# A change to a kernel

A Trainium2 kernel in Tile. Each change is traced through the code before it is run; then its result is given, and at the end why.

## The inputs

From the reference program:

~~~python
D_MODEL = 1024
BATCH = 1
SEQ = 256
DEPTH = 4
N_MIXERS = 3
EPS = 1e-6
D_FF = -(-8 * D_MODEL // (3 * 256)) * 256
FOURIER_GROUP = 128
N_FOURIER_GROUPS = D_MODEL // FOURIER_GROUP
S5_GROUP = 16
S5_GROUPS = D_MODEL // S5_GROUP
S5_STATE = 64
S5_DT_MIN = 1e-3
S5_DT_MAX = 1e-1
HEAD_DIM = 64
HEADS_PER_GROUP = D_MODEL // HEAD_DIM
DILATED_GROUPS = ((128, 1), (512, 4), (2048, 16))
N_ATTN_GROUPS = len(DILATED_GROUPS)
N_ATTN_HEADS = N_ATTN_GROUPS * HEADS_PER_GROUP
QKV_WIDTH = N_ATTN_GROUPS * 3 * HEADS_PER_GROUP * HEAD_DIM
ATTN_OUT = HEADS_PER_GROUP * HEAD_DIM
NUM_BUCKETS = 32
MAX_DISTANCE = 1024
N_LAYERS_A = (DEPTH + 2) // 3
N_LAYERS_B = (DEPTH + 1) // 3
N_LAYERS_C = DEPTH // 3
DEPTH_2 = 2
SSD_HEADS = 16
SSD_HEAD_DIM = 64
D_SSD = SSD_HEADS * SSD_HEAD_DIM
SSD_GROUPS = 2
SSD_STATE = 128
SSD_CONV = 4
SSD_CHUNK = 256
CONV_DIM = D_SSD + 2 * SSD_GROUPS * SSD_STATE
ATT_HEADS = 8
ATT_HEAD_DIM = 128
D_ATT = ATT_HEADS * ATT_HEAD_DIM
IDX_HEADS = 8
def setup_inputs(seed=0):
    out = dict(first_inputs(seed))
    for name, value in second_inputs(seed + 1).items():
        if name != "x":
            out[name + "_2"] = value
    return out
def setup_inputs(seed=0):
    import zlib
    import numpy as np
    out = dict(_drawn_inputs(seed))
    spreads = {}
    factors = {'s5_lambda_re': 34.821,
     'attn_q_gain': 4.033,
     'attn_k_gain': 4.183,
     'norm_ffn1_2': 5.644,
     'norm_mix_2': 2.824,
     'conv_b_2': 11.276,
     'ssd_norm_2': 19.682,
     'norm_ffn2_2': 7.997,
     'final_norm_2': 8.055,
     'd_skip_2': 8.0}
    for name, (base, spread) in spreads.items():
        noise = np.random.default_rng([zlib.crc32(name.encode()), seed]).standard_normal(out[name].shape)
        drawn = base * np.exp(spread * noise) if base else spread * noise
        out[name] = jnp.asarray(drawn.astype(out[name].dtype))
    for name, factor in factors.items():
        out[name] = (out[name] * factor).astype(out[name].dtype)
    return out
~~~

## The kernel

This version passes the check below. Parts that the changes do not touch are left out, as marked.

~~~python
import math
from contextlib import ExitStack
import numpy as np
import concourse.bass as bass
import concourse.tile as tile
from concourse import mybir
from concourse._compat import with_exitstack
F32 = mybir.dt.float32
F32R = mybir.dt.float32r
I32 = mybir.dt.int32
AF = mybir.ActivationFunctionType
OP = mybir.AluOpType
AX = mybir.AxisListType
P = 128
T = 256
D = 1024
NT = T // P
KC = D // P
FF = 2816
EPS = 1e-6
SLAB = 1024
RATE = 2.6
TOPK = 3
HEADS = 2
DSA = 1
STEPS = 6
XN = 4
RAWB = 4
SPB = 4
# ... lines 30 to 36 stand in the diff
CT = 4
CU = 2
QT = 5
IK = 3
OB = 0
OS = 2
OR = 6
QD = 7
AE = 4
ISM = 1000
EA = 11
UNITS = (None, 0, 1, 2, None, 3)
ATTN_OUT = ((0, 0), (0, 1), (0, 2), (1, 0), (1, 1), (0, 3), (1, 2), (1, 3))
MIX_ORDER = tuple("qi bc x0 z0 x1 z1 q0 k0 v0 q1 k1 v1".split())
MIX_OUT = tuple(c for g in (0, 4, 2, 6) for k in (g, g + 1) for c in (2 * k, 2 * k + 1))
class Task:
    def __init__(self, fn, delay):
        self.fn, self.left, self.done = fn, delay, False
    def cancel(self):
        self.fn = lambda: None
class Sched:
    def __init__(self):
        self.tasks = []
    def defer(self, fn, delay):
        t = Task(fn, delay)
        self.tasks.append(t)
        return t
    def pace(self, fns, every, wait=0):
        return [self.defer(f, wait + every * (i + 1)) for i, f in enumerate(fns)]
    def pipeline(self, n, stages, every, wait=0):
        def step(s):
            def f():
                for fn, lag in sorted(stages, key=lambda x: -x[1]):
                    if 0 <= s - lag < n:
                        fn(s - lag)
            return f
        return self.pace([step(s) for s in range(n + stages[-1][1])], every, wait)
    def join(self, n, fn, delay):
        left = [n]
        def arrive():
            left[0] -= 1
            if left[0] == 0:
                self.defer(fn, delay)
        return arrive
    def _run(self, t):
        self.tasks.remove(t)
        t.fn()
        t.done = True
    def tick(self):
        for t in list(self.tasks):
            t.left -= 1
        for t in sorted(self.tasks, key=lambda t: t.left):
            if t.left <= 0 and not t.done:
                self._run(t)
    def _next(self):
        return min(self.tasks, key=lambda t: t.left)
    def require(self, task):
        while not task.done:
            self._run(self._next())
    def require_in(self, tasks, k):
        while k in tasks and tasks[k] is None:
            self._run(self._next())
        if k in tasks:
            self.require(tasks[k])
    def flush(self):
        while self.tasks:
            self._run(self._next())
class Weights:
    def __init__(self, nc, pool, raw_bufs, split_bufs, ahead):
        self.nc, self.pool = nc, pool
        self.raw_bufs, self.split_bufs, self.ahead = raw_bufs, split_bufs, ahead
        self.specs, self.raw, self.ready = [], {}, {}
        self.n_dma = self.n_split = self.n_used = 0
        self.on_split = None
    def add(self, ap):
        self.specs.append(ap)
    def _dma(self):
        i = self.n_dma
        ap = self.specs[i]
        w = ap.shape[1]
# ... lines 117 to 120 left out
    def _split(self):
# ... lines 122 to 124 left out
        r = self.raw.pop(i)
# ... lines 126 to 128 left out
        self.nc.scalar.activation(hi[:, :w], r, AF.Copy)
# ... lines 130 to 145 left out
    def take(self):
# ... lines 147 to 151 left out
        return self.ready.pop(i)
# ... lines 153 to 156 left out
def tile_two_blocks(ctx: ExitStack, tc: tile.TileContext, A, out, upto=None, taps=None):
# ... lines 158 to 162 left out
    small = ctx.enter_context(tc.tile_pool(name="small", bufs=4))
# ... lines 164 to 167 left out
    S = Sched()
    W = Weights(nc, wpool, RAWB, SPB, SPB - 2)
    def big(dt, name):
        return arena.tile([P, 2048], dt, tag="A", name=name)
    def tmp(dt=F32, name="tmp", n=512):
        return temps.tile([P, n], dt, tag="B", name=name, bufs=BB) if n == 512 else \
            temps.tile([P, n], dt, tag=f"B{n}", name=name, bufs=4)
    def acc():
        return accp.tile([P, 512], F32, tag="acc", name="acc")
    def aux():
        return auxp.tile([P, 512], F32, tag="aux", name="aux")
# ... lines 179 to 240 left out
    def product(ps, lhs, rhs, start, stop):
        nc.tensor.matmul(ps, lhs.hi, rhs.hi, start=start, stop=False, skip_group_check=True)
        nc.tensor.matmul(ps, lhs.hi, rhs.lo, start=False, stop=False, skip_group_check=True)
        nc.tensor.matmul(ps, lhs.lo, rhs.hi, start=False, stop=stop, skip_group_check=True)
# ... lines 245 to 260 left out
    class Normed:
# ... lines 262 to 277 left out
        def squares(self, h):
            for t in range(NT):
                j = tmp(name="sq")
# ... lines 281 to 294 left out
        def transposes(self, h):
            if self.hi is None:
                self.hi, self.lo = big(F32R, "xhi"), big(F32R, "xlo")
            for kk in range(2):
                ps = aux()
# ... lines 300 to 305 left out
                for u in range(2):
                    kc = h * 4 + kk * 2 + u
                    s = slice(kc * T, (kc + 1) * T)
                    parts.append((self.hi[:, s], self.lo[:, s], ps[:, u * T:(u + 1) * T],
                                  gains[:, self.col * KC + kc:self.col * KC + kc + 1]))
                for hi, _, p, g in parts:
                    nc.scalar.activation(hi, p, AF.Copy, scale=g)
                for hi, lo, p, g in parts:
                    nc.vector.scalar_tensor_tensor(lo, p, g, hi.bitcast(F32), OP.mult, OP.subtract)
        def chunk(self, kc, t):
            S.require(self.tasks[kc // 4])
            s = slice(kc * T + t * P, kc * T + (t + 1) * P)
            return Pair(self.hi[:, s], self.lo[:, s])
        def chunk_by_parity(self, kc, t):
            S.require(self.tasks[kc // 4])
            s = slice(kc * T + 1 - t, (kc + 1) * T, 2)
            return Pair(self.hi[:, s], self.lo[:, s])
    def slab_step(pss, src, k0, slab, first, last):
        hi, lo = slab
        order = [(kk, t) for kk in range(2) for t in range(NT)]
        for i, (kk, t) in enumerate(sorted(order, key=lambda v: v[1]) if last else order):
            rhs = Pair(hi[:, kk * 512:(kk + 1) * 512], lo[:, kk * 512:(kk + 1) * 512])
            product(pss[t], src(k0 + kk, t), rhs, first and kk == 0, last and kk == 1)
            if i % 2 == 1:
                S.tick()
    def in_proj(xn, nblk, evict, src=None, after_head=None, bank=lambda b: acc()):
        head = {}
        for b, s in order_in(nblk):
            if b not in head:
                head[b] = [bank(b) for _ in range(NT)]
            slab_step(head[b], src(b) if src else xn.chunk, 2 * s, W.take(), s == 0, s == 3)
            if s == 3:
                evict(b, head.pop(b))
                if b == 1 and after_head is not None:
                    after_head()
    def out_proj(src, nk, scale, xn, order=None):
        n, ps = nk // 2, {}
        for h, s in order or [(h, s) for h in range(2) for s in range(n)]:
            if s == 0:
                ps[h] = [acc() for _ in range(NT)]
            slab_step(ps[h], src, 2 * s, W.take(), s == 0, s == n - 1)
# ... lines 347 to 351 left out
    class Chunks:
        def __init__(self, n):
            self.tiles = [(big(F32R, "yhi"), big(F32R, "ylo")) for _ in range(-(-n // 8))]
            self.tasks = {}
        def parts(self, k, n=1):
            hi, lo = self.tiles[k // 8]
            s = slice(k % 8 * T, (k % 8 + n) * T)
            return Pair(hi[:, s], lo[:, s])
        def put(self, k, n, ps):
            p = self.parts(k, n)
            nc.scalar.activation(p.hi, ps, AF.Copy)
            nc.vector.tensor_tensor(p.lo, ps, p.hi.bitcast(F32), OP.subtract)
        def __call__(self, k, t):
            S.require_in(self.tasks, k)
            hi, lo = self.tiles[k // 8]
            s = slice(k % 8 * T + t * P, k % 8 * T + (t + 1) * P)
            return Pair(hi[:, s], lo[:, s])
    def ffn(xn, scale, nxt):
        hT = Chunks(22)
        waiting = []
        def trans(blocks):
            pts = []
            for b, hb in blocks:
                pt = aux()
# ... lines 376 to 382 left out
        def evict(b, ps):
            hb = tmp(name="hb")
            for t in range(NT):
                s = tmp(name="silu", n=256)
# ... lines 387 to 391 left out
            if b % 2 == 1 or b == 10:
# ... lines 393 to 395 left out
                for c, _ in blocks:
# ... lines 397 to 399 left out
    def fourier(xn, nxt):
# ... lines 401 to 407 left out
        for q in range(4):
            pss = [(aux if q == 2 else acc)() for _ in range(NT)]
# ... lines 410 to 414 left out
            for t in range(NT):
                if q == 0:
                    ys[t] = Pair(big(F32R, "yfhi"), big(F32R, "yflo"))
                hi, lo = ys[t].hi[:, q * 512:(q + 1) * 512], ys[t].lo[:, q * 512:(q + 1) * 512]
                r = xn.rstd[:, t:t + 1]
                nc.scalar.activation(hi, pss[t], AF.Copy, scale=r)
# ... lines 421 to 424 left out
        for q in range(4):
            ps = acc()
            for u in range(2):
                g = 2 * q + u
                for i, (t, c) in enumerate(((t, c) for t in range(NT) for c in range(2))):
                    s = slice(g * 256 + c * P, g * 256 + (c + 1) * P)
                    m = slice((t * 2 + c) * 256, (t * 2 + c + 1) * 256)
# ... lines 432 to 438 left out
    def bias_vectors():
        rb = tmp(name="rb")
        nc.gpsimd.dma_start(rb[:33, :48], A["rel_bias"])
        vec = dram.tile([16, 1024], F32, name="vec")
        oh = [tmp(name="hot") for _ in range(2)]
        for j in range(2):
            nc.gpsimd.dma_start(oh[j][:33], A["bucket_hot"][:, j * 512:(j + 1) * 512])
        def sums(j):
            ps = aux()
            if j == 0:
                nc.tensor.matmul(ps[:16], rb[:33, :16], oh[0][:33], start=True, stop=True)
            else:
                for g in (1, 2):
                    c = slice((g - 1) * 256, g * 256)
                    nc.tensor.matmul(ps[:16, c], rb[:33, 16 * g:16 * g + 16], oh[1][:33, c],
                                     start=True, stop=True)
            row = tmp(name="row")
# ... lines 456 to 463 left out
    def attention(xn, nxt):
# ... lines 465 to 473 left out
        def permuted_rstd():
            ps = aux()
            for t in range(NT):
                for h in range(2):
                    nc.tensor.matmul(ps[64 * h:64 * h + 64, t:t + 1], ident[:, 1 - t::2], xn.rstd[:, h:h + 1],
                                     start=t == 0, stop=True, skip_group_check=True, tile_position=(0, 64 * h))
# ... lines 480 to 482 left out
        def qk_tile(u, g):
            if g == 0:
                qk[u, 0] = big(F32, "qk01")
            elif g == 2 and (u, 1) not in qk:
                qk[u, 1] = big(F32, "qk2")
            return qk[u, g // 2][:, g % 2 * 1024:(g % 2 + 1) * 1024]
        def v_tile(half, g):
            if g == 0:
                vt[half] = big(F32, "v01")
            elif g == 2 and (2 * half, 1) not in qk:
                qk[2 * half, 1] = big(F32, "qk2")
            t = vt[half][:, g * 1024:(g + 1) * 1024] if g < 2 else qk[2 * half, 1][:, 1024:2048]
            return t.rearrange("p (t c) -> p t c", t=NT)
        def evict(b, ps):
            half, u, g = unit_block(b)
            if u is None:
# ... lines 499 to 501 left out
                for t in range(NT):
                    r = xn.rstd[:, t:t + 1] if g == 0 else rk[:, t:t + 1]
                    nc.scalar.activation(v[:, t], ps[t], AF.Copy, scale=r)
# ... lines 505 to 508 left out
            js, qn = [tmp(name="qsq") for _ in range(NT)], []
# ... lines 510 to 530 left out
            dst = qk_tile(u, g)
            def trans():
                for w in range(2):
                    pt = aux()
# ... lines 535 to 538 left out
                    for j in range(2):
                        o = dst[:, w * 512 + j * T:w * 512 + (j + 1) * T]
# ... lines 541 to 547 left out
                        nc.scalar.activation(o, i, AF.Copy, scale=gq[:, w * 3 + g:w * 3 + g + 1])
# ... lines 549 to 551 left out
        def load_bias(j):
            bias[j] = big(F32, "bias")
# ... lines 554 to 558 left out
        def scores(u, hp, t):
            if t == 1 and hp == 0:
                load_bias(u * 2 + 1)
            pss = [aux(), aux()]
# ... lines 563 to 566 left out
            for g, kt, n in order:
                for e in range(2):
                    m = qk[u, g // 2][64 * e:64 * e + 64, g % 2 * 1024:(g % 2 + 1) * 1024]
                    at = 512 + hp * T + kt * P * (n == 128)
                    nc.tensor.matmul(pss[e][:, col:col + n], m[:, hp * T + t * P:hp * T + (t + 1) * P],
                                     m[:, at:at + n], start=True, stop=True)
                col += n
            state[u, hp, t] = pss, [tmp(name="sc") for _ in range(2)], \
                [small.tile([P, 4], F32, tag="st", name="st", bufs=10) for _ in range(2)]
# ... lines 576 to 579 left out
        def exps(u, hp, t):
            for _, s, st in zip(*state[u, hp, t]):
                nc.scalar.activation(s, s, AF.Exp, scale=-1.0, bias=st[:, 0:1], accum_out=st[:, 2:3])
        def divide(u, hp, t):
            for _, s, st in zip(*state[u, hp, t]):
                nc.vector.reciprocal(st[:, 3:4], st[:, 2:3])
            for _, s, st in zip(*state[u, hp, t]):
                nc.gpsimd.tensor_scalar(s, s, st[:, 3:4], None, OP.mult)
        def probs(u, hp, t):
            pts = []
            for s in state[u, hp, t][1]:
                pt = aux()
# ... lines 592 to 595 left out
        def evict_probs(u, hp, t):
            pTs = []
            for pt in state[u, hp, t]:
                pTs.append(tmp(name="pT"))
                nc.scalar.activation(pTs[-1], pt, AF.Copy)
            state[u, hp, t] = pTs
        def values(u, hp, t):
# ... lines 603 to 605 left out
            po = aux()
            for j, (g, kt) in enumerate(keys):
                for e, pT in enumerate(state[u, hp, t]):
                    c = u % 2 * 256 + (2 * hp + e) * 64
                    nc.tensor.matmul(po[64 * e:64 * e + 64, :P], v_tile_of(u // 2, g)[:, kt, c:c + 64],
                                     pT[:, j * P:(j + 1) * P], start=j == 0, stop=j == 3,
                                     skip_group_check=True, tile_position=(0, 64 * e))
            state[u, hp, t] = po
        def put(u, hp, t):
            p, po = oT.parts(2 * u + hp), state.pop((u, hp, t))[:, :P]
            nc.scalar.activation(backwards(p.hi)[:, t], po, AF.Copy)
# ... lines 617 to 635 left out
        def src(b):
# ... lines 637 to 640 left out
        in_proj(xn, 18, evict, src)
# ... lines 642 to 684 left out
    def transposed(src, widths=128):
        ps = aux()
        for j, v in enumerate(src):
            nc.tensor.transpose(ps[:, j * P:(j + 1) * P], v, ident)
        return ps
    def mixer(xn, nxt, li):
        yT = Chunks(16)
        rows = small.tile([P, 48], F32, tag="rows", name="rows", bufs=2)
        nc.gpsimd.dma_start(rows, bass.AP(tensor=A["ssd_rows"].tensor, offset=A["ssd_rows"].offset + li * 48,
# ... lines 694 to 696 left out
        V = {}
# ... lines 698 to 704 left out
        def small_block():
            hi, lo = W.take()
            ps = aux()
            for kc in range(KC):
                S.require(xn.tasks[kc // 4])
                s = slice(kc * 88, (kc + 1) * 88)
# ... lines 711 to 713 left out
            raw = tmp(name="smallT", n=256)
            nc.vector.tensor_copy(raw[:88], ps[:88, :T])
            def natural():
                pt = aux()
# ... lines 718 to 720 left out
            def index_key(pt):
                n = small.tile([P, NT, 88], F32, tag="nat", name="nat", bufs=2)
                kk = tmp(name="kidx", n=256)
# ... lines 724 to 736 left out
        def index_keys():
            ps = transposed([V["kk"][:, t * P:(t + 1) * P] for t in range(NT)])
            kT = tmp(name="kiT", n=256)
            nc.scalar.activation(kT, ps[:, :T], AF.Copy)
# ... lines 741 to 743 left out
        def index_queries(ps):
            q = []
            for t in range(NT):
                v = tmp(name="qi")
                nc.scalar.activation(v, ps[t], AF.Copy, scale=xn.rstd[:, t:t + 1])
                rope(v.rearrange("p (h e) -> p h e", h=8), t, 16, 8)
                q.append(v)
            V["qiT"] = big(F32, "qiT")
            def trans():
                for j in range(2):
                    pt = transposed([q[t][:, (2 * j + u) * P:(2 * j + u + 1) * P]
                                     for u in range(2) for t in range(NT)])
                    nc.scalar.activation(V["qiT"][:, j * 512:(j + 1) * 512], pt, AF.Copy)
            S.defer(trans, 3)
        def index_scores(t, h0):
            n = (t + 1) * P
            per = 512 // n
            if h0 == 0:
                V["sc", t] = tmp(name="iscore", n=256)
            sc = V["sc", t]
            wi = V["wi"]
            banks = [aux(), aux()]
# ... lines 766 to 771 left out
            rs = [tmp(name="relu") for _ in range(2)]
# ... lines 773 to 798 left out
        def key_masks():
            for t in range(NT):
                n = (t + 1) * P
                sc = V.pop(("sc", t))
# ... lines 803 to 807 left out
        def conv_block(b, ps):
            nat = []
            for t in range(NT):
                v = tmp(name="xbc")
                nc.scalar.activation(v, ps[t], AF.Copy, scale=xn.rstd[:, t:t + 1])
                nat.append(v)
            def trans(j):
                pt = transposed([nat[t][:, (2 * j + u) * P:(2 * j + u + 1) * P]
                                 for u in range(2) for t in range(NT)])
                i = tmp(name="xbcT")
                nc.scalar.activation(i, pt, AF.Copy)
                c = tmp(name="conv")
# ... lines 820 to 832 left out
            def gated(j, c):
# ... lines 834 to 836 left out
                else:
                    if j == 0:
                        V["bc"] = big(F32, "bc")
# ... lines 840 to 844 left out
        def x_natural(ch, c):
            if "x" not in V:
                V["x"] = big(F32, "xnat")
            pt = transposed([c[:, u * T + t * P:u * T + (t + 1) * P] for t in range(NT) for u in range(2)])
            nc.scalar.activation(V["x"].rearrange("p (t c) -> p t c", t=NT)[:, :, ch * P:(ch + 2) * P],
                                 pt.rearrange("p (t c) -> p t c", t=NT), AF.Copy)
            if ch % 4 == 2:
                heads_ready()
        def gate(b, ps):
            if "z" not in V:
                V["z"] = big(F32, "z")
# ... lines 856 to 860 left out
        def steps():
# ... lines 862 to 864 left out
            def decay():
                nc.vector.tensor_tensor(v, d, rows[:, None, :16].to_broadcast([P, NT, 16]), OP.add)
                nc.vector.scalar_tensor_tensor(e, v, -1.0, v, OP.mult, OP.min)
                nc.scalar.activation(e, e, AF.Exp)
                nc.scalar.activation(ea, rows[:, 16:32], AF.Exp)
# ... lines 870 to 886 left out
            def sums():
                V["cs_ps"] = ps = aux()
# ... lines 889 to 892 left out
            def keep():
                V["cs"] = small.tile([P, 32], F32, tag="cs", name="cs", bufs=2)
                nc.vector.tensor_copy(V["cs"], V.pop("cs_ps")[:, :32])
            def turn():
                V["cs_ps"] = ps = aux()
                for t in range(NT):
                    nc.tensor.transpose(ps[:16, t * P:(t + 1) * P], V["cs"][:, t * 16:(t + 1) * 16], ident)
            def spread():
                r = tmp(name="csT", n=256)
                nc.vector.tensor_copy(r[:16], V.pop("cs_ps")[:16, :T])
                dr = dram.tile([16, T], F32, name="cs_d", tag="cs_d", bufs=2)
                nc.gpsimd.dma_start(dr, r[:16])
                for g in range(2):
                    V["csb", g] = big(F32, "csb")
# ... lines 907 to 909 left out
            for fn, at in ((decay, 2), (ratio, 4), (lambda: series((15, 13, 11, 9)), 6), (softplus, 8), (sums, 12),
                           (keep, 14), (turn, 16), (spread, 18)):
                S.defer(fn, STEPS + at)
        def similar():
            bc = V["bc"]
            banks = [aux() for _ in range(2)]
# ... lines 916 to 930 left out
        def heads(g):
            e, po = {}, {}
            keys = ((slice(0, T), slice(0, T)), (slice(T, T + P), slice(P, T)))
            def fade(h):
                csb = V["csb", h // 8][:, h % 8 * T:(h % 8 + 1) * T]
                e[h] = tmp(name="seg")
# ... lines 937 to 940 left out
            def weigh(h):
                for k, (o, _) in enumerate(keys):
                    nc.vector.scalar_tensor_tensor(e[h][:, o], e[h][:, o], V["dt"][:, k, h:h + 1],
                                                   V["cb", h // 8][:, o], OP.mult, OP.mult)
            def mix(h):
                m = e.pop(h)
                po[h] = ps = aux()
# ... lines 948 to 951 left out
            def collect(h):
                y, v = (V[n].rearrange("p (t c) -> p t c", t=NT)[:, :, h * 64:(h + 1) * 64] for n in ("y", "x"))
                nc.vector.scalar_tensor_tensor(y, v, rows[:, 32 + h:33 + h],
                                               po.pop(h)[:, :128].rearrange("p (t c) -> p t c", t=NT),
                                               OP.mult, OP.add)
            if "y" not in V:
                V["y"] = big(F32, "y")
# ... lines 959 to 964 left out
        def normalize(g):
            s = slice(g * 512, (g + 1) * 512)
# ... lines 967 to 972 left out
            def squares():
                for t in range(NT):
                    j = tmp(name="ysq")
# ... lines 976 to 980 left out
            def apply():
                for t in range(NT):
                    y = V["y"][:, t * D + g * 512:t * D + (g + 1) * 512]
                    nc.scalar.activation(y, y, AF.Copy, scale=st["r"][:, t:t + 1])
# ... lines 985 to 989 left out
        def ssd_chunks(j):
            pt = transposed([V["y"][:, t * D + (2 * j + u) * P:t * D + (2 * j + u + 1) * P]
                             for u in range(2) for t in range(NT)])
            for u in range(2):
# ... lines 994 to 997 left out
                nc.scalar.activation(p.hi, i, AF.Copy, scale=g)
                nc.vector.scalar_tensor_tensor(p.lo, i, g, p.hi.bitcast(F32), OP.mult, OP.subtract)
        def qk_block(u, w, ps):
            nat = []
            for t in range(NT):
                v = tmp(name="qnat")
                nc.scalar.activation(v, ps[t], AF.Copy, scale=xn.rstd[:, t:t + 1])
                rope(v.rearrange("p (h e) -> p h e", h=4), t, 0, 16)
                nat.append(v)
            if w == 0:
                V["qk", u] = big(F32, "dqk")
            dst = V["qk", u][:, w * 1024:(w + 1) * 1024]
            def trans():
                for j in range(2):
                    pt = transposed([nat[t][:, (2 * j + k) * P:(2 * j + k + 1) * P]
                                     for k in range(2) for t in range(NT)])
                    nc.scalar.activation(dst[:, j * 512:(j + 1) * 512], pt, AF.Copy)
            return S.defer(trans, QT)
        def v_block(u, ps):
            if u == 0:
                V["v"] = big(F32, "dv")
            for t in range(NT):
                nc.scalar.activation(V["v"][:, u * 1024 + t * 512:u * 1024 + (t + 1) * 512], ps[t], AF.Copy,
# ... lines 1021 to 1023 left out
            cols = ((0, slice(0, P)), (1, slice(P, 3 * P)))
            def scores(h):
                sc[h] = ps, s, st = aux(), tmp(name="dsc"), small.tile([P, 8], F32, tag="dst", name="dst", bufs=6)
# ... lines 1027 to 1045 left out
            def probs(h):
                s = sc.pop(h)[1]
                po[h] = transposed([s[:, j * P:(j + 1) * P] for j in range(3)])
            def evict_probs(h):
                pt, po[h] = po[h], tmp(name="dpT")
                nc.scalar.activation(po[h][:, :384], pt[:, :384], AF.Copy)
            def values(h):
                pT = po[h]
                po[h] = ps = aux()
# ... lines 1055 to 1058 left out
            def put(h):
                yT.put(8 + u * 4 + h, 1, po.pop(h)[:, :T])
# ... lines 1061 to 1079 left out
    class S5:
        def __init__(self):
# ... lines 1082 to 1091 left out
            self.wb, self.ct = {}, {}
            self.plan()
        def run(self, n):
            self.credit += n
            while self.jobs and self.credit > 0:
                f, cost = self.jobs.pop(0)
                f()
                self.credit -= cost
        def plan(self):
# ... lines 1101 to 1103 left out
            def load():
                R["p"] = big(F32, "s5p")
# ... lines 1106 to 1108 left out
            def load_bc():
                R["b"], self.c = big(F32, "s5b"), big(F32, "s5c")
# ... lines 1111 to 1115 left out
            def sm(name):
                k = {"q": "zr", "n": "zi", "t2": "t"}.get(name, name)
                at = 1408 + 64 * slots.setdefault(k, len(slots))
                R[name] = R["p"][:, at:at + 64]
# ... lines 1120 to 1157 left out
            def tables():
                p = R["pk"]
                self.pbc = big(F32, "s5pbc")
# ... lines 1161 to 1163 left out
                for r in range(2):
                    nc.scalar.activation(pb[:64, r], p[:64, r, :, 7::-1], AF.Copy)
                    nc.scalar.activation(pb[64:, r], p[64:, r, :, 0:8], AF.Copy)
                    nc.scalar.activation(pc[:64, r], p[:64, r, :, 1:9], AF.Copy)
                    nc.scalar.activation(pc[64:, r], p[64:, r, :, 8:0:-1], AF.Copy)
# ... lines 1169 to 1192 left out
            def bbar(h):
                def f():
                    if h == 0:
                        self.bb = big(F32, "s5bb")
                    s = slice(32 * h, 32 * h + 32)
# ... lines 1198 to 1200 left out
                    cmul([o[:, r, s] for r in range(2)], [b[:, r, s] for r in range(2)], f_,
                         tmp(name="s5t").rearrange("p (g k) -> p g k", k=16))
# ... lines 1203 to 1206 left out
            job(lambda: nc.scalar.activation(c()[:, 1], c()[:, 1], AF.Copy, scale=-1.0), 0)
            def sums(side, part):
                def f():
                    if "sum" not in R:
                        R["sum"] = big(F32, "s5sum")
                    x, y = (self.c, R["pc"]) if side == "c" else (self.bb, R["pb"])
                    if part == 0:
# ... lines 1214 to 1219 left out
            def product_jobs(side, m):
                s = slice(4 * m, 4 * m + 4)
# ... lines 1222 to 1224 left out
                def first():
                    y = R["pc"] if side == "c" else R["pb"]
                    st["t"] = tmp(name="s5pr")
# ... lines 1228 to 1246 left out
            def set_c(m):
                def begin():
                    if m == 0:
                        cur["s"] = big(F32, "s5set")
# ... lines 1251 to 1258 left out
            def set_b(i, m):
                def begin():
                    if i == 0:
                        S.require(done[15])
                        cur["wbo"] = big(F32, "s5wb")
                    elif i >= 2:
                        S.require(turned[i - 2])
                def turn():
                    k, half = m // 2, slice(m % 2 * 1024, (m % 2 + 1) * 1024)
                    if k == KEEP[0] and m % 2 == 0:
                        self.wb[k] = cur["wbo"]
                    elif k in KEEP and m % 2 == 0:
                        self.wb[k] = big(F32, "wb")
                    o = self.wb.get(k, cur["wbo"])[:, half]
                    b = parts_of(m)
                    for h in range(2):
                        ps = transposed([b[:, 2 * h + u, r] for u in range(2) for r in range(2)])
                        nc.scalar.activation(o[:, h * 512:(h + 1) * 512], ps, AF.Copy)
# ... lines 1277 to 1292 left out
        def load_wb(self, k):
            self.wb[k] = big(F32, "wb")
            nc.sync.dma_start(self.wb[k], self.wb_d[k])
        def load_ct(self, k, tile=None):
            self.ct[k] = big(F32, "ct") if tile is None else tile
            nc.sync.dma_start(self.ct[k], self.ct_d[k])
        def taps(self, m, ct):
            fwd, bwd = aux(), aux()
            c = self.c.rearrange("p (r g k) -> p r g k", r=2, g=64)
            bb = self.bb.rearrange("p (r g k) -> p r g k", r=2, g=64)
            ct = ct.rearrange("p (q r k) -> p q r k", q=4, r=2)
            def step(ps, at, r, q, lo, hi, rhs):
                g = 4 * m + q
                n = 16 if q == 3 else 32
                lhs = bb[:, r, g:g + n // 16].rearrange("p g k -> p (g k)")
                nc.tensor.matmul(ps[32 * q:32 * q + n, at:at + rhs.shape[1]], lhs[lo:hi], rhs,
                                 start=r == 0 and at == 0, stop=r == 1, skip_group_check=True,
                                 tile_position=(lo, 32 * q))
# ... lines 1311 to 1313 left out
            for r in range(2):
                for q in range(4):
                    step(bwd, 0, r, q, 64, 128, ct[64:, q, r, 16:])
                    step(fwd, 16, r, q, 0, 64, ct[:64, q, r, :112])
            nc.tensor.matmul(fwd[:112, :16], ident[:, :112], self.skip[:, m * 16:(m + 1) * 16],
                             start=False, stop=True, skip_group_check=True)
            if m % 2 == 0:
                self.kt = tmp(name="taps")
            o = self.kt[:112, m % 2 * 240:(m % 2 + 1) * 240]
            nc.scalar.activation(o[:, :112], bwd[:112, :112], AF.Copy)
            nc.scalar.activation(o[:, 112:], fwd[:112, :P], AF.Copy)
# ... lines 1325 to 1330 left out
            kd = self.kd.rearrange("m (q k) x -> k (m q) x", q=4)
            nc.sync.dma_start(self.local_d[i][16 * j:16 * j + 16].rearrange("k (g x) -> k g x", g=16),
                              kd[:16, 16 * i:16 * i + 16, (7 - j) * 16:(7 - j) * 16 + 128])
        def load_local(self, i):
            t = big(F32, "local")
            nc.sync.dma_start(t, self.local_d[i])
            return t
        def first_half(self, xn):
            def begin():
                self.run(1000)
                self.U = big(F32, "U")
            fs = [f for both in zip(*[self.turn_in(xn, 0, e) for e in range(2)]) for f in both]
            def end():
                self.gather(0)
                for k in (3, 4, 5):
                    self.load_wb(k)
            self.early = S.pace([begin] + fs + [end], 1, EA)[-1]
        def turn_in(self, xn, h, e):
            st = {}
            k2 = 2 * h + e
            def flip():
                st["pt"] = transposed([x[:, t, (2 * k2 + u) * P:(2 * k2 + u + 1) * P]
                                       for u in range(2) for t in range(NT)])
            def gain():
                st["h"], st["q"] = tmp(name="hT"), tmp(name="hq")
                for u in range(2):
                    kc = 2 * k2 + u
                    gcol = gains[:, xn.col * KC + kc:xn.col * KC + kc + 1]
                    nc.scalar.activation(st["h"][:, u * T:(u + 1) * T].rearrange("p (j c) -> p j c", j=8),
                                         st["pt"][:, u * T:(u + 1) * T].rearrange("p (c j) -> p j c", j=8),
                                         AF.Copy, scale=gcol)
            def blocks():
                for u in range(2):
                    s = slice(u * T, (u + 1) * T)
                    nc.vector.transpose(st["q"][:, s].rearrange("p (s j k) -> p j s k", s=2, j=8), st["h"][:, s])
            def spread():
                if e == 0:
                    self.banks = [(acc if h else aux)() for _ in range(4)]
                for m in range(4):
                    for q in range(4):
                        nc.tensor.transpose(self.banks[q][:, (4 * e + m) * 32:(4 * e + m + 1) * 32],
                                            st["q"][32 * q:32 * q + 32, m * P:(m + 1) * P],
                                            ident[32 * q:32 * q + 32, 32 * q:32 * q + 32])
            return flip, gain, blocks, spread
        def gather(self, h):
            for q in range(4):
                o = self.U.rearrange("p (q h x) -> p q h x", q=4, h=2)[:, q, h]
                if h == 0:
                    nc.scalar.activation(o, self.banks[q][:, :256], AF.Copy)
                else:
                    by_m = lambda v: v.rearrange("p (m c) -> p m c", c=32)
                    nc.vector.tensor_tensor(by_m(o), by_m(self.banks[q][:, :256]),
                                            self.rows[:, None, :].to_broadcast([P, 8, 32]), OP.mult)
        def mix(self, xn, nxt):
            self.run(1000)
            S.require(self.last)
            S.require(self.early)
            second = [self.turn_in(xn, 1, e) for e in range(2)]
            for k in range(2):
                for f in second:
                    f[k]()
            r = xn.rstd
            pick = small.tile([P, 32], F32, tag="s5pick", name="s5pick", bufs=1)
            for t in range(NT):
                nc.vector.tensor_scalar(pick[:, t * 16:(t + 1) * 16], self.sel[:, 128:144], r[:, t:t + 1], None, OP.mult)
            ps = acc()
            nc.tensor.matmul(ps[:, :32], self.sel[:, :P], pick, start=True, stop=True)
            self.rows = small.tile([P, 32], F32, tag="s5rows", name="s5rows", bufs=1)
            nc.vector.tensor_copy(self.rows, ps[:, :32])
            U = self.U
            for q in range(4):
                o = U[:, q * 512:q * 512 + 256].rearrange("p (m c) -> p m c", c=32)
                nc.vector.tensor_tensor(o, o, self.rows[:, None, :].to_broadcast([P, 8, 32]), OP.mult)
            for f in second:
                f[2]()
            for _ in range(2):
                W.split_ahead()
            for k in range(8):
                if k not in self.wb:
                    self.load_wb(k)
# ... lines 1411 to 1498 stand in the diff
            for i, f in enumerate(first):
                f()
                if i >= ISC and i % ISM:
# ... lines 1502 to 1509 stand in the diff
                if i >= OB and i % OS == 0:
                    next(between, lambda: None)()
            for f in between:
# ... lines 1513 to 1520 stand in the diff
            rest = S.defer(rest, OR)
            for k in range(4, 8):
                oT.tasks[k] = rest
            def evict(b, ps):
                for t in range(NT):
                    sg = tmp(name="sg", n=256)
                    nc.scalar.activation(sg, ps[t][:, 256:], AF.Sigmoid)
                    nc.vector.tensor_tensor(sg, ps[t][:, :256], sg, OP.mult)
                    xv = x[:, t, b * 256:(b + 1) * 256]
                    nc.vector.tensor_tensor(xv, xv, sg, OP.add)
                if b % 2 == 1:
                    nxt.half_ready(b // 2)
            in_proj(xn, 4, evict, src=lambda b: oT, bank=lambda b: (aux if b == 1 else acc)())
        def outputs(self, b, ps, oT):
            yT, gl = tmp(name="y"), tmp(name="gelu")
            def gelu():
                for u in range(2):
                    nc.scalar.activation(gl[:, u * T:(u + 1) * T].rearrange("p (c j) -> p j c", j=8),
                                         yT[:, u * T:(u + 1) * T].rearrange("p (j c) -> p j c", j=8),
                                         AF.Gelu_apprx_tanh)
            return lambda: nc.vector.transpose(yT, ps), gelu, lambda: oT.put(2 * b, 2, gl)
    kinds = [k for k, _ in layers]
    shared = {}
    def rope_setup():
        shared["rope"] = rope_tables()
        shared["tri"] = consts.tile([P, T], F32, name="tri")
        nc.gpsimd.dma_start(shared["tri"], A["tri"])
        shared["causal"] = consts.tile([P, P], F32, name="causal")
        nc.gpsimd.dma_start(shared["causal"], A["causal"])
    bias_task = S.defer(bias_vectors, 200) if "attention" in kinds else None
    rope_task = S.defer(rope_setup, 120) if "mix" in kinds else None
    norms = []
    for kind, i in layers:
        norms.append(Normed(i + {"ffn": 4, "ffn1": 8, "mix": 10, "ffn2": 12}.get(kind, 0)))
    s5 = S5() if any(k == "s5" for k, _ in layers) else None
    for n, (kind, i) in enumerate(layers):
        if kind == "s5":
            norms[n].only_scale = True
            norms[n].on_half = lambda h, xn=norms[n]: h == 0 and s5.first_half(xn)
            if n:
                s5.run(1)
                S.defer(lambda: setattr(W, "on_split", lambda: s5.run(RATE)), 6)
            else:
                s5.run(1000)
                S.require(s5.last)
    for h in range(2):
        norms[0].half_ready(h)
    if kinds[0] == "fourier":
        norms[0].squares(0)
        norms[0].squared[0].cancel()
        S.require(norms[0].tasks[0])
    last = Normed(0)
    last.only_scale = True
    final = {}
    def final_gain():
        final["g"] = big(F32, "gf")[:, :D]
        nc.sync.dma_start(final["g"], bass.AP(tensor=A["final_norm"].tensor, offset=A["final_norm"].offset,
                                              ap=[[0, P], [1, D]]))
        final["y"] = big(F32, "yout").rearrange("p (t d) -> p t d", t=NT)
    def times_gain(h):
        if h == 0:
            final_gain()
            for t in range(NT):
                nc.vector.tensor_tensor(final["y"][:, t, :512], x[:, t, :512], final["g"][:, :512], OP.mult)
    last.on_half = times_gain
    norms.append(last)
    for n, (kind, i) in enumerate(layers):
        nxt = norms[n + 1]
        if kind == "fourier":
            fourier(norms[n], nxt)
        elif kind == "attention":
            attention(norms[n], nxt)
        elif kind == "s5":
            W.on_split = None
            s5.mix(norms[n], nxt)
        elif kind == "mix":
            mixer(norms[n], nxt, i)
        else:
            ffn(norms[n], 1.0 if kind == "ffn" else 0.5, nxt)
        if taps is not None and (kind, i) in taps:
# ... lines 1601 to 1603 left out
    for t in range(NT):
        for h, eng in enumerate((nc.scalar, nc.sync)):
            c = slice(h * 512, (h + 1) * 512)
            o = final["y"][:, t, c]
            if h == 0:
                nc.scalar.activation(o, o, AF.Copy, scale=r[:, t:t + 1])
# ... lines 1610 to 1737 left out
~~~

## The check

Each version is built for the chip and then run in the instruction-level simulator with its race detector on. The run must end, and the outputs must be finite and agree with the reference within bounds. A version can fail by a data race, a semaphore race, a deadlock, NaN or inf, wrong values, a read of memory that it has not written, or a refusal by the build. The simulator fills memory that was never written with NaN and refuses most reads of bytes that still belong to an earlier tile. Tile gives a tile its slot at its first write; tiles of one tag take their slots in the order in which the code first writes them, while other ready work may be reordered; a deadlock over slots is found when the kernel is built.

## Change 1, to the kernel above

~~~diff
--- before.py
+++ after.py
@@ -30,7 +30,7 @@
 BB = 12
 AR = 13
 GD = 3
-ISC = 45
+ISC = 30
 DS = (0, 1, 2, 3, 4, 4, 5, 5)
 IP = 5
 TW = 14
@@ -1411,88 +1411,85 @@
             def u_of(m, q):
                 return U[:, q * 512 + m * 32:q * 512 + (m + 1) * 32]
             es = [big(F32, "es") for _ in range(2)]
+            for e in es:
+                nc.gpsimd.memset(e[:, :64], 0.0)
             ends = {}
             def chunk_ends(k):
-                ps = aux()
+                ends[k] = ps = aux()
                 for u in range(2):
-                    for q in range(4):
-                        m = 2 * k + u
-                        nc.tensor.matmul(ps[32 * q:32 * q + 32, u * 256:(u + 1) * 256], u_of(m, q),
-                                         self.wb[k][:, u * 1024 + q * 256:u * 1024 + (q + 1) * 256],
-                                         start=u == 0, stop=True, skip_group_check=True, tile_position=(0, 32 * q))
-                ends[k] = tmp(name="ends")
-                nc.scalar.activation(ends[k], ps, AF.Copy)
+                    for r in range(2):
+                        for q in range(4):
+                            for d in range(2):
+                                at = u * 1024 + q * 256 + r * P + 64 * d
+                                o = (r * 8 + u * 4 + q) * 32
+                                nc.tensor.matmul(ps[64 * d:64 * d + 64, o:o + 32], self.wb[k][:, at:at + 64],
+                                                 u_of(2 * k + u, q)[:, ::1 - 2 * d], start=True, stop=True,
+                                                 skip_group_check=True, tile_position=(0, 64 * d))
             def place(k):
-                e = ends.pop(k)
-                ps = transposed([e[:, u * 256 + r * P:u * 256 + (r + 1) * P] for r in range(2) for u in range(2)])
-                src = ps.rearrange("p (r g c) -> p r g c", r=2, g=8)
-                dst = es[k // 4].rearrange("p (c r g) -> p r g c", r=2, g=32)[:, :, k % 4 * 8:k % 4 * 8 + 8]
-                if k < 4:
-                    nc.vector.tensor_copy(dst[:64], src[:64])
+                src = ends.pop(k).rearrange("p (r g c) -> p r g c", r=2, g=8)[:, :, :, :31]
+                dst = es[k // 4].rearrange("p (c r g) -> p r g c", r=2, g=32)[:, :, k % 4 * 8:k % 4 * 8 + 8, 1:]
+                if k in (2, 3):
+                    nc.vector.tensor_copy(dst, src)
                 else:
-                    nc.scalar.activation(dst[:64], src[:64], AF.Copy)
-                nc.scalar.activation(dst[64:], src[64:, :, :, ::-1], AF.Copy)
+                    nc.scalar.activation(dst, src, AF.Copy)
             for k in range(2):
                 chunk_ends(k)
-            for k in range(2, 4):
-                place(k - 2)
-                chunk_ends(k)
-            for k in range(2, 4):
                 place(k)
             for f in second:
                 f[3]()
             self.gather(1)
-            for k in range(4, 8):
+            for k in range(2, 8):
                 chunk_ends(k)
-                if k >= 5:
-                    place(k - 1)
-            place(7)
-            H = [big(F32, "H") for _ in range(2)]
-            for r in range(2):
-                h = H[r].rearrange("p (g c) -> p g c", g=64)
-                nc.gpsimd.memset(h[:64, :, 0:1], 0.0)
-                nc.gpsimd.memset(h[64:, :, 31:32], 0.0)
+                place(k)
             def scan_ops(w):
                 a8 = self.a8[:, :, 32 * w:32 * w + 32].rearrange("p (k r) g -> p k r g", k=2)
                 t = small.tile([P, 2, 2, 32], F32, tag=f"s5t{w}", name="s5t", bufs=1)
                 swapped = bass.AP(tensor=t.tensor, offset=t[:, 1, 1:2].offset, ap=[t.ap[0], [-32, 2], [1, 32]])
                 e = es[w].rearrange("p (c r g) -> p c r g", r=2, g=32)
-                for c in range(1, 31):
+                for c in range(2, 32):
                     yield lambda: nc.vector.tensor_tensor(t, a8, e[:, c - 1, None].to_broadcast([P, 2, 2, 32]), OP.mult)
                     yield lambda: nc.vector.tensor_tensor(e[:, c], e[:, c], t[:, 0], OP.add)
                     def last():
                         nc.vector.tensor_tensor(e[:, c], e[:, c], swapped, OP.add)
-                        if c in (11, 23, 30):
-                            states(w, c - 11 if c < 30 else 24, c + 1)
+                        if c in (12, 24, 31):
+                            turn_back(w, {12: 0, 24: 13, 31: 25}[c], c + 1)
                     yield last
-            def states(w, c0, c1):
-                src = es[w].rearrange("p (c r g) -> p r g c", r=2, g=32)
-                gs = slice(32 * w, 32 * w + 32)
-                for r in range(2):
-                    h = H[r].rearrange("p (g c) -> p g c", g=64)
-                    nc.scalar.activation(h[:64, gs, c0 + 1:c1 + 1], src[:64, r, :, c0:c1], AF.Copy)
-                    nc.scalar.activation(h[64:, gs, 31 - c1:31 - c0], src[64:, r, :, c0:c1][:, :, ::-1], AF.Copy)
+            def turn_back(w, c0, c1):
+                if w not in H:
+                    H[w] = big(F32, "H")
+                src = es[w].rearrange("p (c r g) -> p r g c", r=2, g=32)[64:, :, :, c0:c1]
+                dst = H[w].rearrange("p (r g c) -> p r g c", r=2, g=32)[64:, :, :, 32 - c1:32 - c0]
+                nc.scalar.activation(dst, src[:, :, :, ::-1], AF.Copy)
+            H = {}
             ybank = [acc() for _ in range(4)]
-            def part(k, i, local=None):
+            def outputs_of(k, s, q):
+                return ybank[k // 2][32 * q:32 * q + 32, k % 2 * 256:(k % 2 + 1) * 256].rearrange(
+                    "p (j s k) -> p j s k", j=8, s=2)[:, :, s]
+            def within(k, local):
                 for s in range(2):
                     m = 2 * k + s
                     for q in range(4):
-                        o = ybank[k // 2][32 * q:32 * q + 32, k % 2 * 256:(k % 2 + 1) * 256].rearrange(
-                            "p (j s k) -> p j s k", j=8, s=2)[:, :, s]
-                        g = 4 * m + q
-                        if i == 0:
-                            lhs, rhs = u_of(m, q), local[:, m % 4 * 512 + q * P:m % 4 * 512 + (q + 1) * P]
-                        else:
-                            lhs = H[i - 1][:, g * 32:(g + 1) * 32]
-                            at = s * 1024 + q * 256 + (i - 1) * P
-                            rhs = self.ct[k][:, at:at + P]
-                        nc.tensor.matmul(o, lhs, rhs, start=i == 0 and s == 0 and k % 2 == 0, stop=i == 2,
+                        nc.tensor.matmul(outputs_of(k, s, q), u_of(m, q),
+                                         local[:, m % 4 * 512 + q * P:m % 4 * 512 + (q + 1) * P],
+                                         start=s == 0 and k % 2 == 0, stop=False,
                                          skip_group_check=True, tile_position=(0, 32 * q))
+            def entering(k):
+                h = (es[k // 4].rearrange("p (c r g) -> p r g c", r=2, g=32),
+                     H[k // 4].rearrange("p (r g c) -> p r g c", r=2, g=32))
+                for d in range(2):
+                    rows = slice(64 * d, 64 * d + 64)
+                    for r in range(2):
+                        for s in range(2):
+                            for q in range(4):
+                                at = s * 1024 + q * 256 + r * P
+                                nc.tensor.matmul(outputs_of(k, s, q), h[d][rows, r, k % 4 * 8 + 4 * s + q],
+                                                 self.ct[k][rows, at:at + P], start=False, stop=d == 1 and r == 1,
+                                                 skip_group_check=True, tile_position=(64 * d, 32 * q))
             local = [self.load_local(i) for i in range(4)]
             for k in range(4):
                 self.load_ct(k)
             for k in range(8):
-                part(k, 0, local[k // 2])
+                within(k, local[k // 2])
             for k in range(4, 8):
                 self.load_ct(k, local[k - 4])
             first, second = scan_ops(0), scan_ops(1)
@@ -1502,8 +1499,7 @@
                     next(second)()
             oT = Chunks(8)
             for k in range(4):
-                for i in (1, 2):
-                    part(k, i)
+                entering(k)
             between = iter([f for b in range(2) for f in self.outputs(b, ybank[b], oT)])
             for i, f in enumerate(second):
                 f()
@@ -1513,8 +1509,7 @@
                 f()
             def rest():
                 for k in range(4, 8):
-                    for i in (1, 2):
-                        part(k, i)
+                    entering(k)
                 fs = [self.outputs(b, ybank[b], oT) for b in (2, 3)]
                 for f in [f for both in zip(*fs) for f in both]:
                     f()
~~~

### Trace

1. Hunks in order.
- `ISC` 45 → 30: the second scan starts interleaving earlier on VectorE.
- `es`: GpSimd memset of columns 0..63 (c = 0 in layout `(c r g)`).
- `chunk_ends`: operands swapped; `wb` becomes stationary, `u_of(...)` becomes moving with step `1 - 2*d`; output stays in an `aux` bank; the `ends` tmp and the transposes go.
- `place`: one PSUM→SBUF copy of c 0..30 into `es` c 1..31; calls reordered.
- The two `H` tiles with memsets go; `scan_ops` runs c = 2..31; `states` becomes `turn_back`, which writes only `H[w][64:]`.
- `part` splits into `within` and `entering`; `entering` uses 64-row tiles at `(64*d, 32*q)` into `ybank`.
- Last two hunks: `entering(k)` replaces `part(k, 1)`, `part(k, 2)`.

2. `chunk_ends` shapes. The stationary `wb[k][:, at:at+64]` is [128, 64], so the output has 64 partitions, matching `ps[64*d:64*d+64]` and column tile `64*d`. The moving operand is [128, 32]. `o = (r*8 + u*4 + q)*32` runs from 0 to (8+4+3)*32 = 480, ending at 512: one bank. `at` peaks at 1024+768+128+64 = 1984, ending at 2048. Every matmul has `start=True`, each region is written once, and clearing the bits leaves data. All use K = 128, so only column tiles differ.

3. Is the reversed moving operand legal? For d = 1 it reads 32 elements with step −1 inside `u_of`. The Trainium skill does not say whether a moving operand may step backwards. This stays an open risk of refusal at build, not shown by the printed lines.

4. Values of the ends. Old: `U^T wb` gave [c, (r, state)], transposed to [state, c], with the backward half reversed in c. New: `wb^T U` gives [state, c] directly, with d = 1 reversed. The group index `u*4+q` agrees with old `g=8` ordering (u, then q from the partition quadrant). Same numbers.

5. `place` and coverage of `es`. `src` takes c 0..30, `dst` c 1..31, shapes [128, 2, 8, 31] both. k%4 = 0..3 covers g 0..31. The memset covers c = 0, 64 columns. All 2048 columns are written before the scan reads them. One PSUM input per copy; VectorE and ScalarE may read PSUM, GpSimd touches SBUF only.

6. Source of `U` for each k. `u_of(m, q)` spans `q*512 + m*32`; m < 8 (k < 4) is the h = 0 half, m ≥ 8 is written by `gather(1)`. `chunk_ends(4..7)` still come after `self.gather(1)`. k = 2, 3 moved later and read the h = 0 half, already scaled.

7. Scan. New `e[c]` holds old `e[c-1]`. c = 2 computes e[2] += a·e[1], old c = 1; c = 31 is old c = 30. Trip count 30, 90 yields, as before. The lambdas read `c` before the generator resumes, as each is run on receipt. Old forward `H[c+1] = e_old[c]`, `H[0] = 0`; this equals new `es[c]`.

8. `turn_back` ranges: c = 12 gives 0..12, c = 24 gives 13..24, c = 31 gives 25..31. Destinations are 19..31, 7..18, 0..6, so `H[j] = es[31-j]`. Old: `h[j] = e_old[30-j] = es[31-j]`, and `h[31] = 0 = es[0]`. All 32 columns are written for partitions 64..127; `entering` reads `H` only with d = 1, rows 64..127. No unwritten bytes are read.

9. `ISC` = 30: the loop advances `second` for i = 30..89, 60 steps, below 90, so no exhaustion. `turn_back(0)` first fires at i = 32, `turn_back(1)` at i = 62, so `H[0]` precedes `H[1]`. `H[1]` is complete before `rest`, since the remaining 30 steps run first.

10. Slots of tag A (`AR = 13`, its use is left out). `H` is now first written after `local` and `ct[0..3]` instead of before them. The count of `H` tiles stays two, and old `H` was alive during the same span. In addition `es[w]` now lives until `entering`: `es[1]` overlaps `oT` (hi, lo). At `oT`'s first write: alive are `es[1]`, `H[1]`, `ct[4..7]`, possibly `U` already released after `within`, plus `oT` two. `es[0]`, `H[0]`, `ct[0..3]` release after `entering(0..3)`. At the peak, `H[1]`'s first write: 2 `es` + 2 `H` + 8 ct/local = 12, the same set as the old code mid-scan. No new shortage appears in the printed lines.

11. Operands of `entering`. The d = 0 stationary is `es` [64, 32] with step 64 elements; d = 1 is contiguous. Group `k%4*8 + 4*s + q` equals old `g = 4*m+q` modulo 32. `ct[k][rows, at:at+P]` starts at the same partition as the stationary and the row tile. Summing d = 0 and d = 1 reproduces the old K = 128 contraction. Bits: `within` opens each quadrant once with k%2 == 0, s == 0, and the rest have `start=False`, as before.

12. Do two row tiles meet in one bank? Run `entering(0)`: 16 matmuls with d = 0 at tiles (0, 32q) write `ybank[0]`; the next 16 with d = 1 at tiles (64, 32q) write `outputs_of(0, s, q)`, the same bank, quadrants and columns. The last d = 0 matmul (r = 1, s = 1, q = 3) is directly followed by the first d = 1 (q = 0); the same quadrant q = 3 comes four instructions later, q = 0 four after its last d = 0 write. Then `entering(1)` returns to row tile 0 in the same `ybank[0]`.

13. What orders them? The Trainium skill, "TensorE: Matmul & The Clock Gate", states that matmuls start and end in program order but that those in distinct row groups run concurrently, starting a few nanoseconds apart. The Trainium skill, "PSUM — Partial Sum Buffer", states that different row tiles may not access one bank at once, that software must synchronise them, and that such writes raise the collision error. Tile gives two TensorE instructions queue order only. No semaphore or other engine's access stands between d = 0 and d = 1.

14. Contrast with printed code: `taps` puts row 64 into `bwd` and row 0 into `fwd`; `scores` uses `pss[e]`; `spread` uses `banks[q]`. Each row tile there has its own bank. `entering` is the first place that breaks this, and on every k.

15. Weighing. Values, coverage and slots close. The backward-step moving operand (step 3) would be met first, at build, but it is only possible. The row-tile writes into one `ybank` bank (steps 12, 13) are unordered on every schedule, first in `entering(0)`. The forecast is a PSUM bank conflict reported as a data race.

Verdict before the run: it fails with a data race (chance of passing: 27 in 100).

### Result

The version failed with a data race.

~~~text
PsumBankConflict: PSUM bank conflict (core 0): PE WRITE(acc_3442) and the earlier PE WRITE(acc_3442) both use PSUM bank 3, partitions 0-31, and nothing orders them: the earlier instruction is PE instruction #2050 and engine PE is only synchronized with PE instructions through #1973. PSUM collision: two Tensor Engine matmuls from different row tiles (stationary operands at SBUF partitions 0 and 64, tiling mode 64x32) write the same PSUM bank quadrant (partitions 0-31 and 0-31) without ordering. The PE array runs different row tiles of one tiling mode concurrently; on trn2 this is NRT error 1004 (PSUM_COLLISION) at 4 or more fp32 columns per matmul and silently wrong sums at 1-2 columns.
Prior Instruction I-3702 :  PE Matmult out=[dt.float32@acc_3442_set+16:[[512, 32], [32, 8], [1, 16]]] in=[dt.float32@ct_3454_set+1152:[[2048, 64], [1, 128]], dt.float32@es_3126_set+36:[[2048, 64], [64, 32]]] start_tensor_calc=False stop_tensor_calc=False tile_size=(64, 32) tile_position=(0, 0) 
Current Instruction I-3706 :  PE Matmult wait:S[Activation_49]>=254 out=[dt.float32@acc_3442_set:[[512, 32], [32, 8], [1, 16]]] in=[dt.float32@ct_3454_set+131072:[[2048, 64], [1, 128]], dt.float32@H_3567_set+131072:[[2048, 64], [1, 32]]] start_tensor_calc=False stop_tensor_calc=False tile_size=(64, 32) tile_position=(64, 0) 
~~~

## Trying a fix

Steps 12 and 13 found this fault. In `entering(0)`, I-3702 is d = 0, r = 1, s = 1, q = 0 (`es` offset 36); I-3706 is d = 1, r = 0, s = 0, q = 0 (`H`, partition 64). Both write bank 3, partitions 0-31, and PE is synchronised only through #1973.

~~~diff
--- before.py
+++ after.py
@@ -1458,7 +1458,8 @@
                 if w not in H:
                     H[w] = big(F32, "H")
-                src = es[w].rearrange("p (c r g) -> p r g c", r=2, g=32)[64:, :, :, c0:c1]
-                dst = H[w].rearrange("p (r g c) -> p r g c", r=2, g=32)[64:, :, :, 32 - c1:32 - c0]
-                nc.scalar.activation(dst, src[:, :, :, ::-1], AF.Copy)
+                src = es[w].rearrange("p (c r g) -> p r g c", r=2, g=32)[:, :, :, c0:c1]
+                dst = H[w].rearrange("p (r g c) -> p r g c", r=2, g=32)
+                nc.scalar.activation(dst[:64, :, :, c0:c1], src[:64], AF.Copy)
+                nc.scalar.activation(dst[64:, :, :, 32 - c1:32 - c0], src[64:, :, :, ::-1], AF.Copy)
             H = {}
             ybank = [acc() for _ in range(4)]
@@ -1475,15 +1476,12 @@
                                          skip_group_check=True, tile_position=(0, 32 * q))
             def entering(k):
-                h = (es[k // 4].rearrange("p (c r g) -> p r g c", r=2, g=32),
-                     H[k // 4].rearrange("p (r g c) -> p r g c", r=2, g=32))
-                for d in range(2):
-                    rows = slice(64 * d, 64 * d + 64)
-                    for r in range(2):
-                        for s in range(2):
-                            for q in range(4):
-                                at = s * 1024 + q * 256 + r * P
-                                nc.tensor.matmul(outputs_of(k, s, q), h[d][rows, r, k % 4 * 8 + 4 * s + q],
-                                                 self.ct[k][rows, at:at + P], start=False, stop=d == 1 and r == 1,
-                                                 skip_group_check=True, tile_position=(64 * d, 32 * q))
+                h = H[k // 4].rearrange("p (r g c) -> p r g c", r=2, g=32)
+                for r in range(2):
+                    for s in range(2):
+                        for q in range(4):
+                            at = s * 1024 + q * 256 + r * P
+                            nc.tensor.matmul(outputs_of(k, s, q), h[:, r, k % 4 * 8 + 4 * s + q],
+                                             self.ct[k][:, at:at + P], start=False, stop=r == 1,
+                                             skip_group_check=True, tile_position=(0, 32 * q))
             local = [self.load_local(i) for i in range(4)]
             for k in range(4):
~~~

Every `entering` matmul now contracts 128 rows at row tile 0, so no two row tiles share `ybank`. The three ranges fill columns 0..31 of both halves of `H`; the forward half equals `es[c]`, including its zero column. No tile is added, and `es` is last read in the scan. The added ScalarE copies may move the order of events, and a fault behind the first could still show, but values and slots close. Chance of passing: 86 in 100.

The patched version passed the check.

The run confirms the cause: with `entering` at row tile 0 the conflict is gone and no other fault shows; the patched version was not run on a chip. The patch cures the fault and adds no wait merely for order. It gives up the direct read of the forward states in `es`, which are again copied to `H`. The swapped operands and dropped transposes stay. No other printed place needs the same mending.

## Why change 1 failed

The deciding rule is in the Trainium skill, "PSUM — Partial Sum Buffer": different row tiles may not access one bank at the same time, and software must synchronise them. Before the change, `part` contracted all 128 rows at `(0, 32 * q)`, so only one row tile wrote `ybank`. On a chip the harm comes where the two overlap: each matmul writes 128 columns, and that page reports error 1004 from four.

The trace in hindsight. Step 12 decided it, with step 13's rule.

Step 10's conclusion about slots rested in part on left-out lines, the use of `AR` among them. So did the claim, made before the patch was run, that the slots close; the build found no slot deadlock in either version.

Step 13's "No semaphore" is too strong: the message shows that the reported d = 1 matmul waits on a ScalarE semaphore. That wait does not order it behind the d = 0 matmuls, so the step's conclusion stands.

Step 14's "first place that breaks this" is true of the printed lines; for the left-out lines it was not shown.

The build accepted step 3's reversed moving operand. The patched version keeps that operand and passed the check.

To carry over. When a change puts matmuls on more than one row tile, list the PSUM bank and quadrants that each `tile_position` row writes. Writes from two row tiles of one tiling mode to one bank quadrant, even on disjoint columns, need something beyond queue order between them. Otherwise give each row tile its own bank, or keep the writes on one row tile, as the patch does.
